# A change to a kernel

A Trainium2 kernel in Tile. Each change is traced through the code before it is run; then its result is given, and at the end why.

## The inputs

From the reference program:

~~~python
D_MODEL = 1024
BATCH = 1
SEQ = 1024
DEPTH = 1
GDN_HEADS = 4
GDN_HEAD_DIM = 128
GDN_WIDTH = GDN_HEADS * GDN_HEAD_DIM
GDN_CONV = 4
GDN_CHUNK = 64
DIL_HEADS = 8
DIL_HEAD_DIM = 64
DIL_WIDTH = DIL_HEADS * DIL_HEAD_DIM
DIL_PATTERNS = ((128, 1), (512, 4), (2048, 16))
BAND_BLOCK = 128
MIX_WIDTH = GDN_WIDTH + DIL_WIDTH
IN_COLS = 3 * GDN_WIDTH + GDN_WIDTH + 2 * GDN_HEADS + 3 * DIL_WIDTH
D_FF = 2816
FFN_CONV = 3
EPS = 1e-6
D_MIX = D_MODEL
D_A = D_MIX // 2
D_B = D_MIX - D_A
CHUNK = 128
H_A = 4
HD_A = D_A // H_A
H_B = 4
HD_B = D_B // H_B
CONV_W = 31
D_FF_2 = 4 * D_MODEL
IN_COLS_2 = 2 * D_A + 2 * D_B
_drawn_inputs = setup_inputs
def setup_inputs(seed=0):
    out = dict(first_inputs(seed))
    for name, value in second_inputs(seed + 1).items():
        if name != "x":
            out[name + "_2"] = value
    return out
def setup_inputs(seed=0):
    import zlib
    import numpy as np
    out = dict(_drawn_inputs(seed))
    spreads = {}
    factors = {'norm1_w': 3.159,
     'gdn_norm_w': 5.619,
     'norm2_w': 3.696,
     'sgu_ln_g_2': 4.012,
     'sgu_ln_b_2': 8.0,
     'conv_b_2': 3.793,
     'conv_ln_g_2': 2.751,
     'conv_ln_b_2': 7.267}
    for name, (base, spread) in spreads.items():
        noise = np.random.default_rng([zlib.crc32(name.encode()), seed]).standard_normal(out[name].shape)
        drawn = base * np.exp(spread * noise) if base else spread * noise
        out[name] = __import__('jax').numpy.asarray(drawn.astype(out[name].dtype))
    for name, factor in factors.items():
        out[name] = (out[name] * factor).astype(out[name].dtype)
    return out
~~~

## The kernel

This version passes the check below. Parts that the changes do not touch are left out, as marked.

~~~python
from collections import deque
from contextlib import ExitStack
import numpy as np
import concourse.bass as bass
import concourse.tile as tile
from concourse import mybir
from concourse._compat import with_exitstack
F32 = mybir.dt.float32
F32R = mybir.dt.float32r
BF16 = mybir.dt.bfloat16
AF = mybir.ActivationFunctionType
ALU = mybir.AluOpType
AX = mybir.AxisListType
P = 128
S = 1024
H = 512
D = 1024
NT = S // P
# ... lines 19 to 23 left out
NEG = -1.0e30
RWORDS = 28864
FWORDS = 20064
ROWS = [
# ... lines 28 to 32 left out
def shape_constants():
    i = np.arange(P)
    up = i[:, None] <= i[None, :]
    f = np.float32
    sq = [np.eye(P), up, np.repeat((i == P - 1)[:, None], P, 1)]
    for lv in range(7):
# ... lines 39 to 41 left out
        sq.append(-m.T.astype(f) if lv else m)
    diag = np.where(i[:, None] <= i[None, :], 0.0, NEG)
    prev = np.where(i[None, :] <= i[:, None], 0.0, NEG)
    back = i[None, :] - i[:, None]
    near = lambda lo, hi: (back >= lo) & (back <= hi)
    times = near(0, 64) * 1 + ((back >= 0) & (back % 2 == 0))
# ... lines 48 to 54 stand in the diff
    }
class Ev:
    def __init__(self):
        self.done, self.t = False, 0.0
    def set(self, t):
        self.done, self.t = True, t
def after(*evs):
    def cond():
        return max((e.t for e in evs), default=0.0) if all(e.done for e in evs) else -1.0
    return cond
class Task:
    def __init__(self, gen, prio, eng, t, seq):
        self.gen, self.prio, self.eng, self.t, self.seq = gen, prio, eng, t, seq
        self.cond = None
        self.done = Ev()
# ... lines 70 to 72 left out
class Weaver:
    LAT = {"PE": 200.0, "ACT": 140.0, "DVE": 130.0, "POOL": 80.0, "SP": 0.0}
# ... lines 75 to 81 left out
    STEP, SCP, WH = 2, 7, 7
    KP0, KP1, KP2, KP3 = 0, 0, 0, 3
    WIN, WINL, PW = 6000.0, 2500.0, 250.0
    def __init__(self):
        self.free = {k: 0.0 for k in self.LAT}
        self.tasks, self.seq = [], 0
        self.t, self.eng, self.end, self.hold = 0.0, None, None, False
    def spawn(self, gen, prio=5, eng="PE", t=None):
        self.seq += 1
        tk = Task(gen, prio, eng, self.ready() if t is None else t, self.seq)
        self.tasks.append(tk)
        return tk.done
    def ready(self, eng=None):
        if self.end is None:
            return self.t
        return self.end + self.LAT[self.eng] + (self.TOPE if eng == "PE" and self.eng in ("ACT", "DVE") else 0.0)
    def cost(self, eng, ns):
        if eng == "PE" and not self.warm:
            ns *= 2.0
        if self.eng is not None and eng != self.eng:
            self.t = max(self.t, self.ready(eng))
        start = max(self.free[eng], self.t)
        self.free[eng] = self.end = start + ns
        self.eng = eng
    def later(self, ns):
        self.t = self.ready() + ns
        self.eng, self.end = None, None
    def run(self):
        while self.tasks:
            now = self.free["PE"]
            best, key = None, None
            for tk in self.tasks:
# ... lines 114 to 119 left out
                st = max(t, self.free[tk.eng])
# ... lines 121 to 142 left out
class Ring:
    def __init__(self, slots):
        self.q = deque(slots)
    def get(self, eng):
        yield eng, lambda: self.q[0].t if self.q else -1.0
        return self.q.popleft()
    def put(self, slot, t):
        slot.t = t
        self.q.append(slot)
# ... lines 152 to 169 left out
        n, (_, b, x) = self.size(n), fit
# ... lines 171 to 194 left out
        self.hi, self.lo = (v3(b.ap, H) for b in bufs)
# ... lines 196 to 203 left out
def v3(ap, b):
    return ap.rearrange("p (a b) -> p a b", b=b)
class Prog(Weaver):
# ... lines 207 to 211 left out
    def dbg(self, name, ap, sl=None):
        if name in self.dump:
            self.nc.sync.dma_start(self.dump[name] if sl is None else self.dump[name][sl], ap)
    def mm(self, out, lhsT, rhs, start, stop, loose=False):
        n, m = cols(rhs), cols(lhsT)
        load = 112.0 if m > 64 else 56.0
        if rhs.dtype == F32:
            c = max(1.667 * n + 5.0, 2.0 * load)
        elif rhs.dtype == F32R:
            far = lhsT.ap[-1][0] > 1
            c = max(0.417 * n + 13.3, 240.0 if far else load)
        else:
            c = max(0.417 * n, 28.0)
        self.cost("PE", c)
        kw = {"skip_group_check": True} if loose else {}
        self.nc.tensor.matmul(out, lhsT, rhs, start=start, stop=stop, **kw)
# ... lines 228 to 238 left out
    def act(self, out, in_, func=AF.Copy, bias=None, scale=None, accum=None):
        kw = {}
        extra = 0.0
        if bias is not None:
            kw["bias"] = bias
            extra += 0.0 if isinstance(bias, float) else 93.0
        if scale is not None:
            kw["scale"] = scale
            extra += 0.0 if isinstance(scale, float) else 93.0
        if accum is not None:
            kw["accum_out"] = accum
            extra += 93.0
        self.cost("ACT", (52.0 if in_.space == bass.MemoryType.PSUM else 94.0) + 0.833 * cols(in_) + extra)
        self.nc.scalar.activation(out, in_, func, **kw)
    def tt(self, out, a, b, op):
        self.cost("DVE", 75.0 + 1.042 * cols(a))
        self.nc.vector.tensor_tensor(out, a, b, op)
    def ts(self, out, a, s1, op0, s2=None, op1=None):
        n = cols(a)
        self.cost("DVE", (189.0 + 0.521 * n) if n > 64 else (75.0 + 1.042 * n))
        if s2 is None:
            self.nc.vector.tensor_scalar(out, a, s1, None, op0)
        else:
            self.nc.vector.tensor_scalar(out, a, s1, s2, op0, op1)
    def stt(self, out, a, s, b, op0, op1):
        self.cost("DVE", 130.0 + 1.042 * cols(a))
        self.nc.vector.scalar_tensor_tensor(out, a, s, b, op0, op1)
    def vcopy(self, out, in_):
        self.cost("DVE", 75.0 + 1.042 * cols(in_))
        self.nc.vector.tensor_copy(out, in_)
    def ptt(self, out, a, b, op):
        self.cost("POOL", 75.0 + 2.25 * cols(a))
        self.nc.gpsimd.tensor_tensor(out, a, b, op)
    def dma(self, out, in_, nbytes=0):
        self.cost("SP", self.ISSUE)
# ... lines 274 to 279 stand in the diff
            t[0] += 1
        def go():
            fn()
            for t in toks:
                t[0] -= 1
            return
            yield
        return self.spawn(go(), prio, eng)
    def psum(self, name="ps"):
# ... lines 289 to 292 left out
        return self.ps.tile([P, H], F32, name="ps_" + name, tag="ps")
    def rstd(self, out, ss, scale):
        n = cols(ss)
        ms = self.sp.tile([P, 64], F32, name="ms", tag="ms")[:, :n]
        self.cost("POOL", 120.0 + 2.0 * n)
        self.nc.gpsimd.tensor_scalar(ms, ss, scale, EPS, ALU.mult, ALU.add)
        self.cost("POOL", 300.0 + 165.0 * n)
        self.nc.gpsimd.tensor_tensor(out, ms, self.nhalf.to_broadcast([P, n]), ALU.pow)
    def scal(self, name, n, bufs=4):
        return self.sp.tile([P, n], F32, name=name, tag="%s%d" % (name, n), bufs=bufs)
    def fring(self, n, words, kind="F"):
        b = [Buf(self.F if kind == "F" else self.R, words) for _ in range(n)]
# ... lines 305 to 309 left out
    def room(self, n, eng="SP", arena=None):
        arena = arena or self.F
        yield eng, lambda: 0.0 if arena.fits(n) else -1.0
        return Buf(arena, n)
# ... lines 314 to 317 left out
    def put(self, ring, slot):
        ring.put(slot, self.ready())
    def consts(self):
        nc, tc, a, ctx = self.nc, self.tc, self.a, self.ctx
        self.cp = cp = ctx.enter_context(tc.tile_pool(name="cst", bufs=1))
        self.ps = ctx.enter_context(tc.tile_pool(name="ps", bufs=8, space=bass.MemoryType.PSUM))
        self.sp = ctx.enter_context(tc.tile_pool(name="small", bufs=2))
        self.dr = ctx.enter_context(tc.tile_pool(name="dram", bufs=1, space=bass.MemoryType.DRAM))
# ... lines 326 to 337 left out
        self.band = cp.tile([P, 768], F32, name="band")
# ... lines 339 to 342 left out
    def consts2(self, ev):
        nc, a = self.nc, self.a
        nc.sync.dma_start(self.sqt[:, 1:10], a["c_sq"][:, P:10 * P].rearrange("p (m c) -> p m c", c=P))
        rows = sum(n for _, n in ROWS)
# ... lines 347 to 350 left out
        stg = yield from self.room(3 * P)
        st = v3(stg.ap, P)
        for g in range(3):
            top = min(P, rows - g * P)
            for name, n in ROWS:
                src = a[name]
                dims = " ".join("abcd"[:len(src.shape)])
                src = src.rearrange(dims + " -> (" + dims + ")").rearrange("(r c) -> r c", c=P)
                lo, hi = max(self.off[name], g * P), min(self.off[name] + n, (g + 1) * P)
                if lo < hi:
                    self.dma(st[lo - g * P:hi - g * P, g, :], src[lo - self.off[name]:hi - self.off[name], :])
        self.hold = True
        bs = yield from self.room(P)
        self.dma(bs.ap, a["c_band"][:, 768:896], 65536)
        self.dma(self.band, a["c_band"][:, 0:768], 393216)
        yield "PE", ev
        for g in range(3):
            top = min(P, rows - g * P)
            pt = self.psum("prow")
            self.tp(pt[:, :top], st[:top, g, :])
            self.act(self.pcol[:, g * P:g * P + top], pt[:, :top])
        self.act(self.maskb, bs.ap)
        self.act(self.identb, self.ident)
        bs.give()
# ... lines 375 to 378 left out
    def wstream(self, srcs, raw, hl, out, prio=0):
        for src in srcs:
            rs = yield from raw.get("SP")
            k, n = src.shape[0] // P, src.shape[1]
            rt = v3(rs.ap[:, :k * n], n)
            self.dma(rt, src.rearrange("(k p) n -> p k n", p=P), k * P * n * 4)
            yield "ACT"
            hs = yield from hl.get("ACT")
            hi, lo = (v3(x[:, :k * n], n) for x in self.halves(hs.ap))
            self.act(hi, rt)
            yield "DVE"
            self.tt(lo, rt, hi.bitcast(F32), ALU.subtract)
            self.put(raw, rs)
            hs.hi, hs.lo = hi, lo
            hs.t = self.ready()
# ... lines 394 to 397 left out
    def stream(self, srcs, raw, hl, prio=0):
        q = deque()
        self.spawn(self.wstream(list(srcs), raw, hl, q), prio=prio, eng="SP", t=0.0)
# ... lines 401 to 403 left out
        for _ in range(n):
            ws.append((yield from self.pop(q)))
        return ws
    def pop(self, q, eng="PE"):
        yield eng, lambda: q[0].t if q else -1.0
        return q.popleft()
    def bcast(self, src):
        b = Buf(self.F, D)
        if len(src.shape) == 1:
            src = src.rearrange("(o d) -> o d", o=1)
# ... lines 414 to 424 left out
    def norm_tok(self, x, y, j, wb, dst, r=None, prio=None):
# ... lines 426 to 428 left out
        self.task.prio = prio or self.task.prio
# ... lines 430 to 452 left out
    def norm_half(self, evs, ys, yr, name, dst):
        yield "PE", after(*evs)
        for k in range(KD):
# ... lines 456 to 462 left out
            for q, s in enumerate(ys):
                self.tp(pt[:, q * P:(q + 1) * P], s.ap[:, k * P:(k + 1) * P])
            hi, lo = p.hi[:, k % 4], p.lo[:, k % 4]
            self.act(hi, pt, AF.Copy, scale=w)
            self.stt(lo, pt, w, hi.bitcast(F32), ALU.mult, ALU.subtract)
            if k < KD - 1:
                self.hold = True
# ... lines 470 to 472 left out
    def piece(self):
        return Piece([Buf(self.R, 4 * H) for _ in range(2)])
    def hbuf(self):
        return [self.piece() for _ in range(2)]
    def gemm_fm(self, ps, w, c0, h, ks=range(KD)):
# ... lines 478 to 480 left out
    def gemm_tm(self, ps, ws, h, j, n0=0, n1=H, ks=None):
        kk = [(w, q) for w in ws for q in range(w.hi.shape[1])]
        ts = slice(j * P, (j + 1) * P)
# ... lines 484 to 488 left out
    def in_steps(self, mms):
        for k, m in enumerate(mms):
            m()
            if (k + 1) % int(self.STEP) == 0:
                self.hold = True
                yield "PE"
    def proj1(self):
        a, nc = self.a, self.nc
        w_in = a["w_in"][0]
# ... lines 498 to 504 stand in the diff
        srcs = [w_in[:, c:c + 256] for c in range(0, 1536, 256)]
        srcs += [w_in[k * 512:(k + 1) * 512, 1536:2056] for k in range(2)]
        srcs += [w_in[:, c:c + 256] for c in (2056, 2568, 2312, 2824, 3080, 3336)]
        xr = self.fring(8, D)
        hT = [self.hbuf() for _ in range(2)]
        hev = []
        wb = None
        for hf in range(2):
            evs = []
            for j in range(4):
                s = yield from xr.get("SP")
                i = 4 * hf + j
                self.dma(s.ap, a["x"][0, i * P:(i + 1) * P, :], 524288)
                e = Ev()
                e.set(self.ready())
# ... lines 520 to 523 left out
                self.hold = True
# ... lines 525 to 527 left out
        self.spawn(self.drain(xr, 8), prio=4, eng="SP")
        rawr, accr, vsr = (Ring([]) for _ in range(3))
        def rings():
            for r, n, w in ((rawr, 3, 1028), (accr, 2, S), (vsr, 2, S)):
                yield from self.more(r, n, w)
# ... lines 533 to 537 left out
        self.spawn(rings(), prio=4, eng="SP", t=0.0)
        self.spawn(rest(), prio=4, eng="SP", t=self.ready())
        posts, drains = [], []
        first = True
        for part in range(3):
            for blk in range(2):
# ... lines 544 to 547 left out
                got = {}
                for mm, hf in ((0, 0), (1, 0), (0, 1), (1, 1)) if first else ((0, 0), (0, 1), (1, 0), (1, 1)):
# ... lines 550 to 553 left out
                    h, rs = blk * 2 + mm, got[mm]
# ... lines 555 to 564 left out
                first = False
                self.put(hl, w)
        drains += [self.spawn(self.drain(r, n, evs=list(posts)), prio=4, eng="SP") for r, n in ((rawr, 3), (accr, 2), (vsr, 2))]
        zev = Ev()
        self.scalars = self.spawn(self.gdn_scalars(list(posts), zev), prio=3, eng="SP")
        ws = yield from self.pops(q, 2)
        for i in range(NT):
            for n0 in (0, 260):
                ps = self.psum("z")
                self.gemm_tm(ps, ws, hT[i // 4], i % 4, n0, n0 + 260)
                s = yield from st.get("PE")
                def out(s=s, ps=ps, n0=n0, i=i):
                    n = min(260, 512 - n0)
                    self.act(s.ap[:, :n], ps[:, :n], AF.Silu)
                    if n0:
                        self.act(self.ab[:, i], ps[:, 252:260])
                    self.dma(self.zd[i * P:(i + 1) * P, n0:n0 + n], s.ap[:, :n])
                    self.put(st, s)
                e = self.evac("ACT", out)
                self.hold = True
# ... lines 585 to 587 left out
        self.spawn(self.tell(zev, [e]), prio=3, eng="SP")
        drains.append(self.spawn(self.drain(raw, 1), prio=4, eng="SP"))
        self.spawn(self.drain(hl, 2), prio=4, eng="SP")
        self.gdnev = self.spawn(self.gdn(drains), prio=int(self.GP), eng="PE")
        for blk in range(2):
            posts = []
            self.task.prio = int((self.QP0, self.QP1)[blk])
            for part in range(2):
                w = yield from self.pop(q)
                for mm in range(2):
                    m = blk * 2 + mm
                    for hf in range(2):
                        ps = self.psum("dil")
                        yield from self.in_steps([lambda k=k: self.gemm_fm(ps, w, mm * P, hT[hf], (k,)) for k in range(KD)])
# ... lines 602 to 616 stand in the diff
            self.spawn(self.tell(self.qkev[blk], list(posts)), prio=4, eng="SP")
        posts = []
        self.task.prio = int(self.VP)
        for n0 in (0, 256):
            w = yield from self.pop(q)
            for i in range(NT):
                ps = self.psum("dv")
                yield from self.in_steps([lambda k=k: self.gemm_tm(ps, [w], hT[i // 4], i % 4, 0, 256, ks=(k,)) for k in range(KD)])
                s = yield from st.get("PE")
                def out(s=s, ps=ps, i=i, n0=n0):
                    self.act(s.ap[:, :256], ps[:, :256])
                    self.dma(self.vd[i * P:(i + 1) * P, n0:n0 + 256], s.ap[:, :256])
                    self.put(st, s)
                posts.append(self.evac("ACT", out))
                self.hold = True
# ... lines 632 to 636 left out
        for r, n in ((raw, 1), (hl, 1), (st, 2)):
            self.spawn(self.drain(r, n), prio=4, eng="SP")
        self.spawn(self.tell(self.vev, posts), prio=4, eng="SP")
        self.task.prio = 8
    @staticmethod
    def tell(ev, evs):
        yield "SP", after(*evs)
        ev.set(max(e.t for e in evs))
    def norm1(self, s, xr, junk, j, wb, dst, ev, prio):
        yield "ACT", ev
        r = yield from self.rms(s.ap, junk.ap)
        yield from self.norm_tok(s.ap, s.ap, j, wb, dst, r, prio)
        self.put(xr, s)
    def conv4(self, part, h, rs, rawr, accr, vsr, e):
        yield "DVE", after(e)
        m = part * 4 + h
# ... lines 653 to 664 left out
        dst = (self.qf, self.kf, self.vf)[part]
# ... lines 666 to 677 left out
    def gdn_scalars(self, evs, zev):
# ... lines 679 to 684 left out
        rs = tb.ap[:, 9 * NC4:9 * NC4 + 64].rearrange("p (h c) -> p h c", c=NT)
# ... lines 686 to 703 left out
        beta, xa, e, s, s2, acc, g, gc, gl, ngc = (col(n) for n in ("beta", "xa", "e", "s", "s2", "acc", "g", "gc", "gl", "ngc"))
# ... lines 705 to 757 left out
    def gdn_intra(self, c, t):
        gs = self.gs
        K, Q, V, X, KEM, AT, LT, U, T, GKM = t
        E = KEM
        HH = range(GH)
        for dst, src in ((K, self.kf), (Q, self.qf), (V, self.vf)):
# ... lines 764 to 840 left out
        if c:
            pw = self.ps4("w")
# ... lines 843 to 846 left out
    def gdn(self, drains):
# ... lines 848 to 852 left out
        for sl in free.q:
            sl.ap = [v3(sl.buf.ap[:, j * 512:(j + 1) * 512], P) for j in range(10)]
        self.spawn(self.opiece(0, 0), prio=4, eng="SP")
# ... lines 856 to 867 left out
        self.spawn(feed(), prio=3, eng="SP")
# ... lines 869 to 871 left out
        for c in range(NT):
            yield "PE", after(done[c])
            Q, AT, KEM, WT, U, V = self.intra[c]
# ... lines 875 to 911 left out
    def gdn_out(self, c, po, o, og, z, zr):
# ... lines 913 to 917 left out
        self.cost("DVE", 600.0)
        self.nc.vector.tensor_reduce(so, osq, AX.X, ALU.add)
        self.tt(so, so, gs["sqs2"][:, c], ALU.mult)
# ... lines 921 to 923 left out
        for h in range(GH):
            self.stt(ob[:, h], po[:, h], ro[:, h:h + 1], zz[:, h], ALU.mult, ALU.mult)
# ... lines 926 to 931 left out
        hi, lo = (x[:, :, (c % 4) * P:(c % 4 + 1) * P] for x in self.oT[c // 4][0])
        w = self.par("gdn_norm_w", 0)
        self.act(hi, pt, AF.Copy, scale=w)
        self.stt(lo, pt, w, hi.bitcast(F32), ALU.mult, ALU.subtract)
    def opiece(self, hf, n):
        bufs = []
        for _ in range(2):
            bufs.append((yield from self.room(4 * H, arena=self.R)))
        self.op[hf][n] = p = Piece(bufs)
        self.oT[hf][n] = p.hi, p.lo
    def dil(self):
        nc = self.nc
        self.rd = self.dr.tile([8, S], F32, name="rd")
        self.md = self.dr.tile([8, 16 * P], F32, name="md")
        self.mf = [self.dr.tile([8, S], F32, name="mf%d" % x) for x in range(2)]
        sta, mov = Ring([]), Ring([])
        sta.bufs, mov.bufs = [], []
        yield "SP", after(self.gmem)
        mb = yield from self.room(2 * P)
# ... lines 951 to 957 stand in the diff
            s = Slot(b.ap)
            s.buf = b
            self.spawn(self.dil_aug(s, ring, ring is mov), prio=4, eng="ACT")
        def memory():
            yield from unit(mov)
            yield from unit(sta)
            yield from self.opiece(1, 0)
            for r in (sta, mov, sta, sta):
                yield from unit(r)
            for hf in range(2):
                yield from self.opiece(hf, 1)
        self.spawn(memory(), prio=4, eng="SP")
# ... lines 970 to 978 stand in the diff
                yield "SP"
            yield "SP", after(*maxs)
            mb.give()
        self.spawn(scan(), prio=9, eng="SP")
        vr, ptr, stage, recr = (Ring([]) for _ in range(4))
        def fill():
            for r, n, w in ((vr, 2, 1536), (ptr, int(self.PTR), H), (stage, 2, S), (recr, 1, S), (vr, 2, 1536), (self.wraw, 2, D)):
                yield from self.more(r, n, w)
            self.filled.set(0.0)
        self.spawn(fill(), prio=4, eng="SP")
        V = {}
        def loadv(pr):
            for pat in (0, 1):
                s = yield from vr.get("SP")
                vt = v3(s.ap, 192)
                self.cost("POOL", 500.0)
                nc.gpsimd.memset(vt[:, :, 64:128], 1.0)
                for hh in range(2):
                    src = self.vd[:, (2 * pr + hh) * 64:(2 * pr + hh + 1) * 64]
                    o = vt[:, :, hh * 128:hh * 128 + 64]
                    if pat == 0:
                        self.dma(o, src.rearrange("(b j) c -> j b c", j=P), 262144)
                    else:
                        self.dma(o, src.rearrange("(m x) c -> m x c", x=8), 262144)
                e = Ev()
                e.set(self.ready())
                V[pr, pat] = (vt, s, e)
                self.hold = True
                yield "SP"
        def allv():
            yield "SP", after(self.vev)
            for pr in range(4):
                yield from loadv(pr)
            yield from self.drain(vr, 4)
# ... lines 1013 to 1028 stand in the diff
        fins, last = [], []
        for pr in range(4):
            den, ob = [], {}
            for hh in (1, 0):
                h = 2 * pr + hh
                yield "SP", after(self.vev)
                last = [self.spawn(self.dil_pv(pr, hh, box, here[h], bb.ap, V, vr, ptr, stage, ob, mov, sta), prio=5, eng="PE")]
                den += last
                self.hold = True
                yield "SP"
            fins.append(self.spawn(self.dil_fin(pr, ob, den, stage, recr), prio=4, eng="SP"))
        yield "SP", after(*last)
        bb.give()
        for r, n in ((sta, 2), (mov, 1), (ptr, int(self.PTR))):
            yield from self.drain(r, n)
        yield "SP", after(*fins)
        for r, n in ((stage, 2), (recr, 1)):
            yield from self.drain(r, n)
    def drain(self, ring, n, eng="SP", evs=()):
        yield eng, after(*evs)
        for _ in range(n):
            s = yield from ring.get(eng)
            s.buf.give()
    def more(self, ring, n, words, arena=None):
        if not hasattr(ring, "bufs"):
            ring.bufs = []
        for _ in range(n):
            b = yield from self.room(words, arena=arena)
            ring.bufs.append(b)
            s = Slot(b.ap)
# ... lines 1059 to 1099 stand in the diff
                    j = junk[:, o:o + n]
                    w = band[:, 256 + o:512 + o] if c >= 8 else band[:, 256 - n:256]
                    self.cost("DVE", 80.0 + 1.042 * n)
                    nc.vector.tensor_tensor_reduce(j, ps[:, o:o + n], w, 1.0, -3.0e38, ALU.add, ALU.max, mt[:, c:c + 1])
            evs.append(self.evac("DVE", go, prio=int(self.SCANP)))
        if h > self.SCANO:
            yield "PE", after(self.gdone[h - 1 - int(self.SCANO)])
        for g in range(4):
# ... lines 1108 to 1110 left out
            for b in (2 * g, 2 * g + 1):
                kw, n = slice(max(b - 1, 0) * P, (b + 1) * P), 256 if b else 128
                scores(ps[:, o:o + n], q.ap, slice(b * P, (b + 1) * P), lambda t: t[:, kw])
                todo.append((o, n, b))
# ... lines 1115 to 1130 stand in the diff
        self.put(sta, q)
        self.put(mov, k)
        yield "PE", after(*evs)
        pt = self.psum("mt")
        self.tp(pt[0:16, 0:P], mt)
# ... lines 1136 to 1150 stand in the diff
        self.act(s.ap[64:128, S:2 * S], flat(slice(64, 128)), AF.Copy, scale=0.0)
        for r in () if moving else (64, 96):
            yield "ACT"
            self.act(s.ap[r:r + 1, S:2 * S], flat(slice(r, r + 1)), AF.Identity, bias=1.0, scale=0.0)
        self.put(ring, s)
# ... lines 1156 to 1168 stand in the diff
        yield "PE", after(e)
        kn, kr, q = box.pop(h)
        QA, QB = (q.ap[:, j * S:(j + 1) * S] for j in range(2))
        def back(ring, s):
            if h == int(self.WH):
# ... lines 1174 to 1176 left out
        loaded = lambda pat: lambda: V[pr, pat][2].t if (pr, pat) in V else -1.0
        second = not hh
        vs = [slice(0, 128), slice(64, 192)][hh]
        O = [self.psum("O"), self.psum("O")]
        def scores(o, t, kw, qw):
            self.mm(o, t[:, kw], qw(QA), True, False, True)
            self.mm(o, t[0:97, S + kw.start:S + kw.stop], qw(QB[0:97]), False, True, True)
        work = [(0, g) for g in range(4)] + [(1, g) for g in range(4)]
        pend, begun = deque(), set()
        def pv(s, out, v, p):
            self.mm(out, v, p, s not in begun, True, True)
            begun.add(s)
        def emit_s(pat, g):
            sl = yield from ptr.get("PE")
            ps = self.psum("T")
            n = 384 if pat == 0 and g == 3 else 512
            for x in range(2):
                b = 2 * g + x
                if pat == 0:
                    qw = slice(b * P, min((b + 2) * P, S))
                    scores(ps[:, 256 * x:256 * x + qw.stop - qw.start], kn.ap, slice(b * P, (b + 1) * P), lambda t: t[:, qw])
                else:
                    r = g + 4 * x
                    scores(ps[:, 256 * x:256 * x + 256], kr.ap, slice(r * P, (r + 1) * P), lambda t: self.eights(t, g))
            if g == 3:
                back(sta, kr if pat else kn)
                if pat:
                    back(mov, q)
                elif h == int(self.WH):
                    self.spawn(self.weights(2), prio=4, eng="SP")
            def band():
                d = sl.ap[:, :n]
                if pat:
                    self.tt(d, ps, mk[:, 256:768], ALU.add)
                elif n == 512:
                    m = mk[:, 0:256].rearrange("p (o c) -> p o c", o=1).to_broadcast([P, 2, 256])
                    self.tt(v3(d, 256), v3(ps, 256), m, ALU.add)
                else:
                    self.tt(d[:, 0:256], ps[:, 0:256], mk[:, 0:256], ALU.add)
                    self.tt(d[:, 256:n], ps[:, 256:n], mk[:, 0:P], ALU.add)
                self.act(d, d, AF.Exp)
            return sl, self.evac("DVE", band)
        def emit_pv(pat, g, sl):
            vt = V[pr, pat][0]
            for x in range(2):
# ... lines 1222 to 1230 stand in the diff
                    pv(g // 2, out, vt[:, g + 4 * x, vs], v3(sl.ap[:, 256 * x:256 * x + 256], P))
            self.put(ptr, sl)
        LA = int(self.LA)
        for it in work[:LA]:
            pend.append((it, (yield from emit_s(*it))))
            self.hold = True
            yield "PE"
        for it in work[LA:] + [None] * LA:
            (pat, g), (sl, ev) = pend.popleft()
            if not g:
                self.hold = True
                yield "PE", loaded(pat)
            yield "PE", after(ev)
            emit_pv(pat, g, sl)
            if second and g == 3:
                self.put(vr, V[pr, pat][1])
            if it is not None:
                pend.append((it, (yield from emit_s(*it))))
            self.hold = True
            yield "PE"
        st = yield from stage.get("PE")
        to = st.ap.rearrange("p (a s x) -> p s a x", a=2, s=2)
        self.act(to[:, 0], v3(O[0], 256))
        self.vcopy(to[:, 1], v3(O[1], 256))
# ... lines 1255 to 1270 stand in the diff
            self.tt(rs.ap[w], ob[hh].ap[w], rs.ap[w], ALU.mult)
        for st in ob.values():
            self.put(stage, st)
        yield "ACT"
        for hf in range(2):
            hi, lo = (x[:, pr, :].rearrange("p (l r) -> p l r", r=8) for x in self.oT[hf][1])
            src = rs.ap.rearrange("p (r l) -> p l r", r=8)[:, 64 * hf:64 * hf + 64, :]
            self.act(hi, src)
            self.tt(lo, src, hi.bitcast(F32), ALU.subtract)
        self.put(recr, rs)
    def sources(self):
        a = self.a
        def out(w):
            return [w[r:r + 256, n:n + H] for b in (0, H) for n in (0, H) for r in (b, b + 256)]
# ... lines 1285 to 1313 left out
        for _ in range(n):
            yield from self.grow()
    def grow(self, eng="SP"):
# ... lines 1317 to 1324 left out
        for hf in range(2):
# ... lines 1326 to 1339 left out
        for hf in range(2):
# ... lines 1341 to 1373 left out
        self.hold = True
    def ffn(self, x, h, hev, nf, np_, up, mid, tail, last):
        G = {}
        self.gT = Ring([self.unit() for _ in range(2)])
        def tile(i, last_, todo):
            kk = [(g, w) for ws, gs in todo for g, w in zip(gs, ws)]
            ts = slice(i * P, (i + 1) * P)
            for n in (0, H):
                ps = self.psum("dn")
                for q, (g, w) in enumerate(kk):
                    self.mm3(ps, g.hi[:, ts], g.lo[:, ts], w.hi[:, 0, n:n + H], w.lo[:, 0, n:n + H], q == 0, q == len(kk) - 1)
                e = self.evac("DVE", lambda xs=x[i][:, n:n + H], ps=ps: self.tt(xs, xs, ps, ALU.add))
                if n and last_:
                    last(i, after(e))
                self.hold = True
                yield "PE"
# ... lines 1390 to 1417 left out
        first = 2 // np_
        ws = yield from self.pops(self.wq, 2)
        for hf in range(2):
# ... lines 1421 to 1467 left out
    def split(self, g, src, lo=0, hi=S, hf=None):
# ... lines 1469 to 1489 left out
        self.spawn(fill(), prio=4, eng="SP")
        self.spawn(units(), prio=4, eng="SP")
# ... lines 1492 to 1497 left out
        def conv3(f, evs, g, hf=None):
# ... lines 1499 to 1584 left out
    def sgu_setup(self):
        a, nc = self.a, self.nc
        got = []
        for _ in range(4):
# ... lines 1589 to 1620 left out
        for lo, hi in cuts:
# ... lines 1622 to 1661 left out
        self.act(y, pb, AF.Silu, scale=self.par("conv_ln_g_2", m), bias=self.par("conv_ln_b_2", m))
        yield "ACT", after(self.lnev)
        hi, lo = (t[:, m] for t in self.oT[hf][1])
# ... lines 1665 to 1679 left out
        self.spawn(self.more(sig, 2, H), prio=4, eng="SP")
        self.cdone = [[Ev() for _ in range(4)] for _ in range(2)]
        W = {}
        for m, hf in ((0, 0), (1, 0), (0, 1), (1, 1), (2, 0), (2, 1), (3, 0), (3, 1)):
# ... lines 1684 to 1714 left out
    def block2(self, h, hev):
# ... lines 1716 to 1718 left out
        for _ in range(8):
# ... lines 1720 to 1724 left out
        self.spawn(self.more(tmp, 1, H), prio=4, eng="SP")
# ... lines 1726 to 1775 left out
        for hf in range(2):
# ... lines 1777 to 1791 left out
        for hf in range(2):
            self.op[hf][1] = self.piece()
            self.oT[hf][1] = (self.op[hf][1].hi, self.op[hf][1].lo)
        for _ in range(2):
# ... lines 1796 to 1808 left out
        for hf in range(2):
            self.spawn(reload(hf), prio=4, eng="SP")
        def ready(ab, hf):
            return after(*self.cdone[hf]) if ab else after(*sev[hf])
        yr = Ring([])
        def more():
            yield "SP", lambda: 0.0 if len(xb) == NT else -1.0
            yield from self.more(yr, 6, D)
        self.spawn(more(), prio=4, eng="SP")
# ... lines 1818 to 1820 left out
        self.spawn(self.drain(yr, 3, evs=hev4[1]), prio=4, eng="SP")
        fw = self.bcast(a["final_g_2"])
        sqr = Ring([])
        self.spawn(self.more(sqr, 2, S), prio=4, eng="SP")
# ... lines 1825 to 1865 left out
        p.spawn(p.main(), prio=8, eng="SP")
# ... lines 1867 to 1892 left out
~~~

## The check

Each version is built for the chip and then run in the instruction-level simulator with its race detector on. The run must end, and the outputs must be finite and agree with the reference within bounds. A version can fail by a data race, a semaphore race, a deadlock, NaN or inf, wrong values, a read of memory that it has not written, or a refusal by the build. The simulator fills memory that was never written with NaN and refuses most reads of bytes that still belong to an earlier tile. Tile gives a tile its slot at its first write; tiles of one tag take their slots in the order in which the code first writes them, while other ready work may be reordered; a deadlock over slots is found when the kernel is built.

## Change 1, to the kernel above

~~~diff
--- before.py
+++ after.py
@@ -48,7 +48,9 @@
     own = np.where(times > 0, np.log(np.maximum(times, 1)), NEG)
     fore, aft = (np.where(near(*x), 0.0, NEG) for x in ((1, 64), (0, 63)))
     top = np.minimum(own, 0.0)
-    band = np.concatenate([prev.T, diag.T, top.T, fore.T, aft.T, top.T, diag, prev, own, aft, fore, own], 1)
+    turn = i.reshape(16, 8).T.reshape(-1)
+    band = np.concatenate([prev.T[turn], diag.T[turn], top.T, fore.T, aft.T, top.T,
+                           diag[:, turn], prev[:, turn], own, aft, fore, own], 1)
     return {
         "c_sq": np.concatenate([x.astype(f) for x in sq], 1),
         "c_band": band.astype(f),
@@ -274,6 +276,10 @@
         self.nc.sync.dma_start(out, in_)
         self.dmaq = max(self.dmaq, self.end + 650.0) + nbytes / 360.0
         self.end = self.dmaq + 900.0
+    def dma2(self, out, in_, nbytes=0):
+        self.cost("POOL", 800.0)
+        self.dq.dma_start(out, in_)
+        self.end += 1500.0 + nbytes / 200.0
     def evac(self, eng, fn, k=1, prio=1):
         toks = list(self.psq)[-k:]
         for t in toks:
@@ -498,7 +504,9 @@
         d = lambda name, r, c: self.dr.tile([r, c], F32, name=name)
         self.qf, self.kf, self.vf = d("qf", 512, S), d("kf", 512, S), d("vf", 512, S)
         self.zd, self.vd = d("zd", S, 512), d("vd", S, 512)
-        self.qk = [[d(n + p, 512, S) for p in ("h", "l")] for n in ("q", "k")]
+        self.qs = self.dr.tile([8, P, S], F32, name="qs")
+        self.kh = [self.dr.tile([8, P, S], F32, name="kh%d" % x) for x in range(2)]
+        self.kl = [d("kl%d" % x, 512, S) for x in range(2)]
         self.ab = self.cp.tile([P, NT, 8], F32, name="ab")
         self.ssq = self.cp.tile([P, 8, NT], F32, name="ssq")
         raw, hl, st = self.fring(2, 2080), self.fring(3, 4160, "R"), self.fring(2, 1040)
@@ -602,15 +610,44 @@
                         s = yield from st.get("PE")
                         def out(s=s, ps=ps, part=part, m=m, hf=hf):
                             hi, lo = (s.ap[:, x * H:(x + 1) * H].bitcast(F32R) for x in range(2))
-                            self.act(hi, ps, AF.Copy, scale=(0.125, 1.0)[part])
-                            if part:
-                                self.tt(lo, ps, hi.bitcast(F32), ALU.subtract)
+                            eights = lambda t: t.rearrange("p (b m r) -> p b r m", r=8, m=16)
+                            rows = lambda t: t.rearrange("p (b r m) -> p b r m", r=8, m=16)
+                            c = slice(hf * H, hf * H + H)
+                            if not part:
+                                self.act(rows(hi), eights(ps))
+                                self.tt(rows(lo), eights(ps), rows(hi.bitcast(F32)), ALU.subtract)
+                                for x in range(4):
+                                    w = slice(x // 2 * 64, x // 2 * 64 + 64)
+                                    o = x % 2
+                                    self.dma(self.qs[2 * m + x // 2, o * 64:o * 64 + 64, c], s.ap[w, o * H:o * H + H], 131072)
                             else:
+                                self.act(hi, ps, AF.Copy, scale=0.125)
                                 self.stt(lo, ps, 0.125, hi.bitcast(F32), ALU.mult, ALU.subtract)
-                            for x, dst in enumerate(self.qk[part]):
-                                self.dma(dst[m * P:(m + 1) * P, hf * H:(hf + 1) * H], s.ap[:, x * H:(x + 1) * H], 262144)
+                                for x in range(4):
+                                    w = slice(x // 2 * 64, x // 2 * 64 + 64)
+                                    o = x % 2
+                                    self.dma(self.kh[0][2 * m + x // 2, o * 64:o * 64 + 64, c], s.ap[w, 0:H], 131072)
+                                self.dma(self.kl[0][m * P:(m + 1) * P, c], s.ap[:, H:2 * H], 262144)
                             self.put(st, s)
-                        posts.append(self.evac("ACT", out))
+                        def turned(s, ps=ps, m=m, hf=hf):
+                            hi, lo = (s.ap[:, x * H:(x + 1) * H].bitcast(F32R) for x in range(2))
+                            eights = lambda t: t.rearrange("p (m r) -> p r m", r=8)
+                            rows = lambda t: t.rearrange("p (r m) -> p r m", r=8)
+                            part = lambda t: t.rearrange("p (r m) -> p r m", r=8)[:, :, hf * 64:hf * 64 + 64]
+                            self.act(rows(hi), eights(ps), AF.Copy, scale=0.125)
+                            self.stt(rows(lo), eights(ps), 0.125, rows(hi.bitcast(F32)), ALU.mult, ALU.subtract)
+                            for x in range(4):
+                                w = slice(x // 2 * 64, x // 2 * 64 + 64)
+                                o = x % 2
+                                self.dma(part(self.kh[1][2 * m + x // 2, o * 64:o * 64 + 64, :]), rows(s.ap[w, 0:H]), 131072)
+                            self.dma(part(self.kl[1][m * P:(m + 1) * P, :]), rows(s.ap[:, H:2 * H]), 262144)
+                            self.put(st, s)
+                        s2 = (yield from st.get("PE")) if part else None
+                        def both(out=out, turned=turned, s2=s2):
+                            out()
+                            if s2:
+                                turned(s2)
+                        posts.append(self.evac("ACT", both))
                         self.hold = True
                         yield "PE"
                 self.put(hl, w)
@@ -951,7 +988,9 @@
         M = v3(mb.ap, P)
         bb = yield from self.room(768)
         self.dma(bb.ap, self.a["c_band"][:, 768:1536], 393216)
-        scans, maxs, got = [[], []], [Ev(), Ev()], Ev()
+        scans, maxs = [[], []], [Ev(), Ev()]
+        mine = [Ev() for _ in range(8)]
+        self.dq = self.nc.gpsimd
         def unit(ring):
             b = yield from self.room(2 * S, arena=self.R)
             ring.bufs.append(b)
@@ -970,9 +1009,10 @@
         def scan():
             for n, h in enumerate(range(8)):
                 yield "SP", after(self.qkev[h // 4])
+                q = yield from sta.get("SP")
                 k = yield from mov.get("SP")
-                q = yield from sta.get("SP")
-                scans[h // 4].append(self.spawn(self.dil_scan(h, k, q, mov, sta, M, got if h == 7 else None), prio=int(self.SCP), eng="SP"))
+                scans[h // 4].append(self.spawn(self.dil_scan(h, k, q, mov, sta, M, mine[h]), prio=int(self.SCP), eng="SP"))
+                yield "SP", after(mine[h])
                 if n % 4 == 3:
                     self.spawn(self.dil_max(M, h // 4, after(*scans[h // 4]), maxs[h // 4]), prio=6, eng="DVE")
                 self.hold = True
@@ -1013,16 +1053,18 @@
         self.spawn(allv(), prio=6, eng="SP")
         box, here = {}, [Ev() for _ in range(8)]
         def load():
-            yield "SP", after(got)
+            yield "SP", after(mine[7])
             for h in (1, 0, 3, 2, 5, 4, 7, 6):
                 box[h] = []
                 for r in (sta, sta, mov):
                     box[h].append((yield from r.get("SP")))
                 kn, kr, q = box[h]
                 self.dil_fetch(1, h, kn)
-                e = self.spawn(self.dil_turn(kn, lambda kr=kr: kr), prio=4, eng="ACT")
                 self.dil_fetch(0, h, q)
-                self.spawn(self.dil_rows(h, q, after(e, maxs[h // 4]), here[h]), prio=4, eng="SP")
+                self.dil_fetch(2, h, kr)
+                e = Ev()
+                e.set(self.ready())
+                self.spawn(self.dil_rows(h, q, after(e, maxs[h // 4]), here[h]), prio=4, eng="POOL")
                 self.hold = True
                 yield "SP"
         self.spawn(load(), prio=4, eng="SP")
@@ -1059,41 +1101,49 @@
             s.buf = b
             self.put(ring, s)
     def dil_fetch(self, x, h, s):
-        r = slice(h * 64, h * 64 + 64)
-        hi, lo = (d[r, :] for d in self.qk[x])
         A, B = (s.ap[:, j * S:(j + 1) * S].bitcast(F32) for j in range(2))
-        for o, i in ((A[0:64], hi), (A[64:128], (lo, hi)[x]), (B[0:64], (hi, lo)[x])):
-            self.dma(o, i, 262144)
+        hi = (self.qs, *self.kh)[x][h]
+        lo = self.kl[x - 1][h * 64:h * 64 + 64, :] if x else hi[0:64]
+        self.dma(A, hi, 524288)
+        self.dma(B[0:64], lo, 524288)
     def dil_turn(self, a, other):
         yield "ACT", lambda: 0.0 if other() else -1.0
         b = other()
-        turn = lambda t: t.rearrange("p (m r) -> p r m", r=8)
         for o, n in ((0, P), (S, 64)):
-            self.act(v3(b.ap[:n, o:o + S], P), turn(a.ap[:n, o:o + S].bitcast(F32)))
+            src = a.ap[:n, o:o + S].bitcast(F32).rearrange("p (b r m) -> p r b m", r=8, m=16)
+            self.act(b.ap[:n, o:o + S].rearrange("p (r b m) -> p r b m", r=8, m=16), src)
     def dil_rows(self, h, q, cond, done):
-        yield "SP", cond
+        yield "POOL", cond
         for r, d in zip((64, 96), self.mf):
-            self.dma(q.ap[r:r + 1, S:2 * S].bitcast(F32), d[h:h + 1, :])
+            self.dma2(q.ap[r:r + 1, S:2 * S].bitcast(F32), d[h:h + 1, :])
         done.set(self.ready())
-    def dil_scan(self, h, k, q, mov, sta, M, got):
+    def dil_scan(self, h, k, q, mov, sta, M, mine):
         nc = self.nc
         self.dil_fetch(0, h, q)
+        landed = self.ready()
+        self.hold = True
+        yield "SP"
         self.dil_fetch(1, h, k)
-        landed = self.ready()
-        KA, KB = (k.ap[:, j * S:(j + 1) * S] for j in range(2))
-        other = []
+        first = Ev()
+        first.set(self.ready())
+        self.hold = True
+        yield "SP"
+        other, more = [], []
+        turn = self.spawn(self.dil_turn(q, lambda: other and other[0]), prio=4, eng="ACT", t=landed)
         def room():
-            other.append((yield from sta.get("ACT")))
-            if got:
-                got.set(self.ready())
-        turn = self.spawn(self.dil_turn(q, lambda: other and other[0]), prio=4, eng="ACT", t=landed)
-        self.spawn(room(), prio=4, eng="ACT", t=0.0)
+            other.append((yield from sta.get("SP")))
+            k = yield from mov.get("SP")
+            self.dil_fetch(2, h, k)
+            more.append(k)
+            mine.set(self.t)
+        second = self.spawn(room(), prio=4, eng="SP", t=0.0)
+        yield "PE", after(first)
         band, junk = self.band, self.djunk
         mt = self.scal("mt", 16, 3)
         evs = []
         def scores(o, t, qw, kw):
-            self.mm(o, t[:, qw], kw(KA), True, False)
-            self.mm(o, t[0:97, S + qw.start:S + qw.stop], kw(KB[0:97]), False, True)
+            self.mm(o, t[:, qw], kw(k.ap[:, 0:S]), True, False)
+            self.mm(o, t[0:97, S + qw.start:S + qw.stop], kw(k.ap[0:97, S:2 * S]), False, True)
         def top(ps, todo):
             def go():
                 for o, n, c in todo:
@@ -1115,16 +1165,18 @@
                 o += n
             top(ps, todo)
             self.hold = True
-        yield "PE", after(turn)
+        self.put(mov, k)
+        yield "PE", after(turn, second)
         self.put(sta, q)
-        q = other[0]
+        q, k = other[0], more[0]
         self.hold = True
+        pair = lambda t, g: t.rearrange("p (a g m) -> p g a m", a=2, g=4)[:, g]
         for g in range(4):
             yield "PE", after(*evs[-2:-1])
             ps = self.psum("S8")
             for x in range(2):
                 r = g + 4 * x
-                scores(ps[:, x * 256:x * 256 + 256], q.ap, slice(r * P, (r + 1) * P), lambda t: self.eights(t, g))
+                scores(ps[:, x * 256:x * 256 + 256], q.ap, slice(r * P, (r + 1) * P), lambda t: pair(t, g))
             top(ps, [(x * 256, 256, 8 + g + 4 * x) for x in range(2)])
             if g < 3:
                 self.hold = True
@@ -1136,15 +1188,16 @@
         yield "ACT"
         t = self.sp.tile([16, P], F32, name="mtt", tag="mtt", bufs=1)
         self.act(t, pt[0:16, 0:P])
-        self.dma(self.md[h:h + 1, :].rearrange("o (x j) -> (o x) j", j=P), t)
-        yield "SP"
+        yield "POOL"
+        self.dma2(self.md[h:h + 1, :].rearrange("o (x j) -> (o x) j", j=P), t)
+        yield "POOL"
         b = slice(8 * h, 8 * h + 8)
         src = self.md[h].rearrange("(x j) -> x j", j=P)
-        self.dma(M[b, 0, :], src[0:8])
-        self.dma(M[b, 1, :].rearrange("b (x m) -> b x m", m=16), src[8:16].rearrange("x (b m) -> b x m", m=16))
+        self.dma2(M[b, 0, :], src[0:8])
+        self.dma2(M[b, 1, :].rearrange("b (x m) -> b x m", m=16), src[8:16].rearrange("x (b m) -> b x m", m=16))
     @staticmethod
     def eights(t, g):
-        return t.rearrange("p (m a g) -> p g a m", a=2, g=4)[:, g]
+        return t.rearrange("p (b a g m) -> p g a b m", a=2, g=4, m=16)[:, g]
     def dil_aug(self, s, ring, moving):
         flat = lambda a: self.sqt[a, 2:10].rearrange("p a b -> p (a b)")
         yield "ACT"
@@ -1156,13 +1209,13 @@
     def dil_max(self, M, g, ev, done):
         yield "DVE", ev
         n = slice(32 * g, 32 * g + 32)
-        a8 = M[n, 0, :].rearrange("p (m x) -> p x m", x=8)
-        self.tt(a8, a8, M[n, 1, :].rearrange("p (x m) -> p x m", m=16), ALU.max)
+        self.tt(M[n, 0, :], M[n, 0, :], M[n, 1, :], ALU.max)
         hi, lo = (M[n, x, :].bitcast(F32R) for x in (1, 0))
         self.act(hi, M[n, 0, :], AF.Copy, scale=-1.0)
         self.stt(lo, M[n, 0, :], -1.0, M[n, 1, :], ALU.mult, ALU.subtract)
+        yield "POOL"
         for x, d in enumerate(self.mf):
-            self.dma(d.rearrange("h (b j) -> (h b) j", j=P)[n], M[n, 1 - x, :])
+            self.dma2(d.rearrange("h (b j) -> (h b) j", j=P)[n], M[n, 1 - x, :])
         done.set(self.ready())
     def dil_pv(self, pr, hh, box, e, mk, V, vr, ptr, stage, ob, mov, sta):
         h = 2 * pr + hh
@@ -1222,9 +1275,9 @@
                 if pat == 0:
                     b = 2 * g + x
                     n = 256 if b < 7 else 128
-                    pw = sl.ap[:, 256 * x:256 * x + n].rearrange("p (l a s b) -> p s l a b", a=2, s=2, b=2)
+                    pw = sl.ap[:, 256 * x:256 * x + n].rearrange("p (q s c l) -> p s q c l", s=2, c=2, l=16)
                     for s in range(2):
-                        out = O[s].rearrange("p (a b l) -> p l a b", a=2, b=2)[:, 16 * b:16 * b + n // 8]
+                        out = O[s].rearrange("p (e h l) -> p h e l", e=4, l=16)[:, b:b + n // P]
                         pv(s, out, vt[:, b, vs], pw[:, s])
                 else:
                     out = O[g // 2].rearrange("p (a b l) -> p b a l", a=2, b=2)[:, g % 2]
@@ -1255,16 +1308,18 @@
         ob[hh] = st
         row = 64 if hh == 0 else 0
         dt = self.scal("den", 8)
-        self.dma(dt, st.ap[row:row + 1, :].rearrange("o (p j) -> o p j", j=8))
+        yield "POOL"
+        self.dma2(dt, st.ap[row:row + 1, :].rearrange("o (p j) -> o p j", j=8))
         yield "DVE"
         self.cost("DVE", 150.0)
         self.nc.vector.reciprocal(dt, dt)
-        self.dma(self.rd[h:h + 1, :].rearrange("o (p j) -> (o p) j", j=8), dt)
+        yield "POOL"
+        self.dma2(self.rd[h:h + 1, :].rearrange("o (p j) -> (o p) j", j=8), dt)
     def dil_fin(self, pr, ob, den, stage, recr):
-        yield "SP", after(*den)
-        rs = yield from recr.get("SP")
+        yield "POOL", after(*den)
+        rs = yield from recr.get("POOL")
         for hh in range(2):
-            self.dma(rs.ap[64 * hh:64 * hh + 64, :], self.rd[2 * pr + hh:2 * pr + hh + 1, :].to_broadcast([64, S]), 262144)
+            self.dma2(rs.ap[64 * hh:64 * hh + 64, :], self.rd[2 * pr + hh:2 * pr + hh + 1, :].to_broadcast([64, S]), 262144)
         yield "DVE"
         for hh in range(2):
             w = slice(64 * hh, 64 * hh + 64)
~~~

### Trace

1. Inventory, in diff order.
- `shape_constants`: `turn` permutes the rows of band blocks 0 and 1 (columns 0:256) and the columns of blocks 6 and 7 (768:1024). Width stays 1536.
- `dma2`: new GPSIMD-queue copy.
- `proj1`: DRAM tiles `qk` become `qs` [8,128,1024], `kh[0..1]`, `kl[0..1]`.
- Evacuation: q in `(b r m)` order, scale moved to k, a second slot `s2` and `turned` for k.
- `dil`: `mine[8]` replaces `got`; `q` is taken before `k`; `load` fetches `kr` instead of turning it.
- `dil_fetch`, `dil_turn`, `dil_rows`, `dil_scan`, `eights`, `dil_max`, `emit_pv`, denominators and `dil_fin`: new layouts, and POOL queue for small copies.

2. `turn`. `i.reshape(16, 8).T.reshape(-1)` gives entry r*16+m = 8m+r: 0, 8, 16, ..., 120, 1, 9, .... So `turn[15]` = 120 and `turn[16]` = 1. The q evacuation reads `(b m r)` and writes `(b r m)`, so stored column b*128+r*16+m holds position b*128+8m+r. Block-local order equals `turn`.

3. Scan masks. The scan output has q on partitions and k on columns. `prev.T[turn]` and `diag.T[turn]` permute q only, and `kh[0]` holds natural k. For block 0 the mask is `band[:, 256 - n:256]` with n=128, which is `diag.T[turn]`. These match.

4. PV masks. `bb` loads columns 768:1536, and `mk[:, 0:256]` is `diag[:, turn]`, `prev[:, turn]`: partitions natural k, columns turned q. Consistent with `kn` from `kh[0]` and `q` from `qs`.

5. Other readers of those columns? `consts2` has `self.dma(bs.ap, a["c_band"][:, 768:896], 65536)` and then `self.act(self.maskb, bs.ap)`. The diff leaves both alone. Before, the concatenation put `prev.T` at 0, `diag.T` at 128, `top.T` at 256, `fore.T` at 384, `aft.T` at 512, `top.T` at 640 and `diag` at 768. So `maskb` was `diag`: 0 where row <= column, else -1e30. Now it is `diag[:, turn]`.
Column 15 now is 0 for rows 0..120, where rows 16..120 used to be masked. Column 16 now is 0 only for rows 0..1, so rows 2..16 are lost. Only columns 0 and 127 keep their old content among the plainly fixed ones.

6. Who consumes `maskb`? The dilated path takes `self.band` in the scan and `bb.ap` as `mk` in `dil_pv`; no printed line of it reads `maskb`. It is prepared beside `identb` before either branch begins. The lines of `gdn_intra` that would read it are left out. A remaining causal 128x128 use is the delta-net chunk, whose K, Q and V come from `kf`, `qf`, `vf` in natural time order, with no permutation anywhere in the diff. A natural-order consumer gets a turned mask. This stays the leading suspicion, resting on an unprinted use.

7. What would the damage look like? -1e30 is an additive mask for an exponent. With rows as keys and columns as queries, the legal region has nonpositive decay differences. In the newly opened entries, such as row 120 column 15, the difference has the opposite sign and spans 105 steps of decay. Once the summed decay passes about 88, fp32 exp is infinite, and infinities of both signs in a matmul sum make NaN. The input change multiplies `norm1_w` by 3.159, which widens the gate projections and makes long decays plausible. With mild decay it would be finite wrong values instead.

8. k storage. For `x` = 0..3, w is rows 0:64 or 64:128 and o selects the destination half; `kh[0]` gets hi twice. `kl[0]` gets lo. `turned` writes `part(...)`, columns r*128+hf*64+m, so both halves fill 1024. `dil_fetch(1)` and `(2)` read `kh[0]`/`kl[0]` and `kh[1]`/`kl[1]`: each written before `qkev`, and DRAM tiles carry tracked dependencies. For q, A is hi over lo and B is `hi[0:64]`, as the old code had it. The 0.125 moved from q to k leaves products equal.

9. Slots of `st`: two. A k trip takes `s`, then `s2`; the earlier trip's `both` returns both through `put`. That evacuation was spawned before the new trip began and needs nothing from it, so no circular wait arises.

10. Scan rings. `dil` provides three `sta` and... the printed `memory()` makes mov, sta, then sta, mov, sta, sta: four `sta`, two `mov`. Head h holds q and k, then `room` takes another `sta` and `mov`. Head h+1 waits on `after(mine[h])`. Natural k is put back after four groups, before waiting on `after(turn, second)`. The chain drains.

11. `dil_turn` reads `(b r m)` as `r b m` and writes `(r b m)`: column r*128+16b+m, position 8(16b+m)+r. `pair(t, g)` on `kh[1]` picks residues g and g+4, 256 columns. `eights` on q in `dil_pv` yields (a, b, m) for g, the same 256 queries in residue order. Agreement.

12. Row maxima. M[.,0] is in r*16+m order. The second copy reads `src[8:16]` as x, (b m) and writes x*16+m in block b: same order, so the plain `max` is right. The mf rows then match q's storage.

13. `emit_pv` pattern 0: pw splits 128 as q,s,c,l, so r = 4s+2... with q counting blocks, s two, c four by size, yet c=2 is given and l=16; 128/(2*2*16) = 2 makes q count 2 per block.

14. Correcting that: stored r = 4a+2s+c, so q runs over (block, a), four for n=256. O is `(e h l)` with e=4 and h=8: e = 2a+c in pattern 1's `(a b l)` for g//2 = s, g%2 = c. The source permuted to `c q l` has sizes 2,n/64,16, and the output `h e l` sizes n/128,4,16. Both have n/2 elements. For n=128, source order is (c, a, l) and output e order is e = 0..3. Pattern 1 writes x (a in r = g+4x) through `(a b l) -> b a l` with `[:, g % 2]`; its printed index x selection stands in lines only partly shown, so e's major digit cannot be settled completely. For n=256 the source runs (c, block, a) while the output runs (block, e), unless r's digits are read otherwise.

15. Rereading r: `(q s c l)` has r = 4a+2s+c with q = 2*block+a, and the rearrange string is `p s q c l`, not `c q l`. So source order is block, a, c, l and output order is block, e=2a+c, l. Step 14's mismatch disappears.

16. `dma2` copies touch SBUF and DRAM only, without a cast or a transpose. The Trainium skill's DMA page ties casts and accumulation to GpSimd and transposes to HWDGE, so these are legal; Tile supplies the waits.

17. Weighing: the dilated branch is consistent throughout. The fault is the stale reader `c_band[:, 768:896]` feeding `maskb`, certain on every schedule if the delta-net branch uses it. Unmasked future entries take exp of large positive decay differences, so the forecast is inf or NaN, with finite wrong values the near alternative.

Verdict before the run: it produces NaN or inf (chance of passing: 12 in 100).

### Result

The version produced NaN or inf.

~~~text
NonfiniteError: dt.float32@ps_gcb_1820_set:[[512, 128], [1, 128]]_acted has 36 nonfinite elements, 0.2197265625%
~~~

## Trying a fix

Step 5 found it: `maskb` receives `diag[:, turn]`. The message gives its 36 of 128 by 128 elements, 0.2197 percent, under the name `ps_gcb`, likely the gated-delta exponent. A repair must restore natural columns; reordering in the copy to `maskb` leaves the table's width and the dilated masks alone.

~~~diff
--- before.py
+++ after.py
@@ -376,5 +376,5 @@
             self.tp(pt[:, :top], st[:top, g, :])
             self.act(self.pcol[:, g * P:g * P + top], pt[:, :top])
-        self.act(self.maskb, bs.ap)
+        self.act(v3(self.maskb, 8), bs.ap.rearrange("p (r m) -> p m r", r=8))
         self.act(self.identb, self.ident)
         bs.give()
~~~

Stored column r*16+m holds natural column 8m+r, so the reordered read gives `maskb` exactly `diag` again, with no new buffer or load. The remaining risks are the left-out declaration of `maskb`, which is assumed to be 128 columns wide, and a fault in the dilated branch that the early stop hid. The masks, maxima and output order of that branch agree on recount, so a pass is the likelier outcome. Chance of passing: 83 in 100.

The patched version passed the check.

The run confirms that natural column order in `maskb` is enough for the check to pass; it does not show what the left-out readers compute, and the patched version was not run on a chip. The tie of `ps_gcb` to an exponent and the width of `maskb` were guesses at left-out lines. The patch cures the fault and gives up no part of the change.

## Why change 1 failed

The rule comes from the kernel before the change and from the passing patch: the columns that `consts2` copies into `maskb` must reach it in natural order. Before the change, block 6 of `c_band` was plain `diag`, so one block served both `maskb` and the dilated path's `bb`.

A chip would be harmed too, though not run there: `maskb` holds its columns in the wrong order, whatever the timing.

The trace in hindsight. Steps 5 and 6 decided it.

False:
- Step 10, "`dil` provides three `sta`": it makes four, as the same step then counts.
- Step 13, "r = 4s+2...", "q counting blocks" and "c four by size": r = 4a+2s+c, q counts block and a together, and c has size 2. Step 14 corrects r and q.
- Step 14, "permuted to `c q l`": the string is `p s q c l`, as step 15 says, so the source orders "(c, a, l)" and "(c, block, a)" are false too. Also "Pattern 1 writes x" and "cannot be settled completely": x picks the key residue in `vt[:, g + 4 * x, vs]`, the output's a is the query residue, and those lines are printed.

Guesses: step 6's consumer was left out, though the message and the run of the patched version support it. Step 7's "infinities of both signs in a matmul sum" was not shown, and its `norm1_w` argument was untested.

The message, not the patched version, settles nonfinite values against merely finite error. The patched version leaves the dilated layouts as the trace found them.

To carry over. When a change permutes or re-lays a block inside a packed constant, list every slice that reads those columns, including readers outside the diff, and check that each one wants the new order.
